# A change to a kernel

A Trainium2 kernel in Tile for eight cores. Each change is traced through the code before it is run; then its result is given, and at the end why.

## The inputs

From the reference program:

~~~python
D_MODEL = 1024
BATCH = 1
SEQ = 1024
DEPTH = 1
CHUNK = 64
HEAD_DIM = 64
RWKV_WIDTH = D_MODEL // 2
ATT_WIDTH = D_MODEL - RWKV_WIDTH
MIX_WIDTH = RWKV_WIDTH + ATT_WIDTH
RWKV_HEADS = RWKV_WIDTH // HEAD_DIM
ATT_HEADS = ATT_WIDTH // HEAD_DIM
KV_HEADS = 2
GROUP = ATT_HEADS // KV_HEADS
KV_WIDTH = KV_HEADS * HEAD_DIM
WINDOW = 128
WINDOW_CHUNKS = WINDOW // CHUNK
DECAY_LORA = 32
ICLR_LORA = 32
VALUE_LORA = 32
GATE_LORA = 96
D_FF = 2816
CONV_WIDTH = 3
N_ATT_COLS = ATT_WIDTH + 2 * KV_WIDTH
N_RWKV_COLS0 = 3 * RWKV_WIDTH + DECAY_LORA + ICLR_LORA + GATE_LORA
N_RWKV_COLS = N_RWKV_COLS0 + VALUE_LORA
N_IN0 = N_ATT_COLS + N_RWKV_COLS0
N_IN = N_ATT_COLS + N_RWKV_COLS
RMS_EPS = 1e-6
LNX_EPS = 64e-5
NEG_INF = -1e30
kernel_name = "hybrid_rwkv7_swa_sink_convffn_adaln"
~~~

The reference program's inputs, by name, type and shape, before any split over the cores:

~~~text
x: bfloat16 [1, 1024, 1024]
c: bfloat16 [1, 1024]
ada_w: bfloat16 [1, 1024, 6144]
ada_b: bfloat16 [1, 6144]
norm_mix_g: bfloat16 [1, 1024]
norm_ffn_g: bfloat16 [1, 1024]
w_in0: bfloat16 [1024, 2464]
w_in: bfloat16 [0, 1024, 2496]
shift_mu0: bfloat16 [1696]
shift_mu: bfloat16 [0, 1728]
rwkv_w0: bfloat16 [1, 512]
rwkv_w_up: bfloat16 [1, 32, 512]
rwkv_a0: bfloat16 [1, 512]
rwkv_a_up: bfloat16 [1, 32, 512]
rwkv_v0: bfloat16 [0, 512]
rwkv_v_up: bfloat16 [0, 32, 512]
rwkv_g_up: bfloat16 [1, 96, 512]
rwkv_k_k: bfloat16 [1, 512]
rwkv_k_a: bfloat16 [1, 512]
rwkv_r_k: bfloat16 [1, 8, 64]
rwkv_lnx_g: bfloat16 [1, 512]
rwkv_lnx_b: bfloat16 [1, 512]
attn_q_gain: bfloat16 [1, 64]
attn_k_gain: bfloat16 [1, 64]
attn_sinks: bfloat16 [1, 8]
w_out: bfloat16 [1, 1024, 1024]
ffn_w_up: bfloat16 [1, 1024, 5632]
ffn_conv_w: bfloat16 [1, 3, 5632]
ffn_conv_b: bfloat16 [1, 5632]
ffn_w_down: bfloat16 [1, 2816, 1024]
~~~

## The kernel

This version passes the check below. Parts that the changes do not touch are left out, as marked.

~~~python
import math
import ml_dtypes
import numpy as np
import concourse.bass as bass
import concourse.tile as tile
from concourse import mybir
from concourse.libnrt import logical_to_physical_core_id
from concourse.replica_groups import PhysicalAddress, get_dma_mask_from_physical
BF = mybir.dt.bfloat16
F32 = mybir.dt.float32
U8 = mybir.dt.uint8
ACT = mybir.ActivationFunctionType
OP = mybir.AluOpType
GROUPS = [list(range(8))]
E05 = math.exp(-0.5)
REF = 32.0 * E05
NEG = -1e30
def input_shard_spec():
    s = ("core_a", "core_b", "hbm")
    return {
        "x": (None, s, None),
        "ada_w": (None, None, s),
# ... lines 23 to 54 left out
def kernel(tc, ins, outs):
    nc = tc.nc
    V, A, G, T, SP = nc.vector, nc.scalar, nc.gpsimd, nc.tensor, nc.sync
# ... lines 58 to 66 left out
    with es:
        keep = es.enter_context(tc.sbuf_pool(name="keep", bufs=1))
        wp = es.enter_context(tc.sbuf_pool(name="wp", bufs=1))
        ps = es.enter_context(tc.psum_pool(name="ps", bufs=4))
        def after(a, b, kind=mybir.DependencyClass.Sync):
            tc.add_manual_dep(a.ins, b.ins.name, mybir.DependencyInfo(kind, mybir.DependencyReason.DATA), reason="order")
        NOSYNC = mybir.DependencyClass.NoSync
        def bank(dt=F32):
            return ps.tile([128, 512 if dt == F32 else 1024], dt, name="b", tag="b")
        def abank(dt=F32):
            return ps.tile([128, 512 if dt == F32 else 1024], dt, name="a", tag="a", bufs=2)
        def cbank(dt=F32):
            return ps.tile([128, 512 if dt == F32 else 1024], dt, name="c", tag="c", bufs=1)
        def gbank(dt=F32):
            return ps.tile([128, 512 if dt == F32 else 1024], dt, name="g", tag="g", bufs=1)
        p1 = tc.sbuf_pool(name="p1", bufs=1)
        p1p = p1.__enter__()
        pe = tc.sbuf_pool(name="pe", bufs=1, side="right")
        pep = pe.__enter__()
        adaw = pep.tile([128, 8, 768], BF, name="adaw")
        wr = pep.tile([128, 8, 3, 64], BF, name="wr")
        xall = pep.tile([128, 4, 8, 256], BF, name="xall")
        xs = pep.tile([128, 1024], BF, name="xs")
        xsT = pep.tile([128, 8, 128], BF, name="xsT")
        junk = pep.tile([128, 1024], BF, name="junk")
        wl = pep.tile([128, 8, 160], BF, name="wl")
        hown = pep.tile([128, 8, 192], BF, name="hown")
        wa = pep.tile([128, 8, 768], BF, name="wa")
        hT = pep.tile([128, 8, 1088], BF, name="hT")
        xo = p1p.tile([128, 1024], BF, name="xo")
        SP.dma_start(out=xo[:], in_=x[0])
        A.preload_act_table_set("natural_log_exp_and_others")
        crow = p1p.tile([16, 128], BF, name="crow")
        A.dma_start(out=crow[0:8, :], in_=ins["c"][0, :].rearrange("(k p) -> k p", p=128))
        A.dma_start(out=crow[8:16, :], in_=ins["norm_mix_g"][0, :].rearrange("(k p) -> k p", p=128))
        adav = ins["ada_w"][0].rearrange("(k p) n -> p k n", p=128)
        cons = keep.tile([128, 576], BF, name="cons")
        A.dma_start(out=cons[:], in_=cst_d[:])
        adab = p1p.tile([6, 128], BF, name="adab")
        A.dma_start(out=adab[:], in_=ins["ada_b"][0, :].rearrange("(j p) -> j p", p=128))
# ... lines 107 to 110 left out
        def load_wr(m):
            return SP.dma_start(out=wr[:, :, m, :], in_=wv[:, :, bass.ds(pid * 64 + (768 + 512 * m), 64)])
        load_wr(1)
        NR = 8
        prow = p1p.tile([NR, 128], BF, name="prow")
        V.memset(prow[:], 0.0)
        def dup(eng, row, ap, prow=prow):
            return eng.dma_start(out=prow[row:row + 1, :].rearrange("o (t c) -> o t c", t=2),
                          in_=ap.unsqueeze(0).unsqueeze(0).to_broadcast([1, 2, 64]))
        mu = ins["shift_mu0"]
        R_W0, R_A0, R_KK, R_MR, R_MK, R_MV, R_ML, R_MG = range(8)
        R_KA, R_RK, R_LG, R_LB, R_QG, R_KG = range(6)
        prow2 = p1p.tile([6, 128], BF, name="prow2")
        G.dma_start(out=prow[R_MR:R_MR + 3, :].rearrange("m (t c) -> m t c", t=2),
                    in_=mu[0:1536].rearrange("(m c) -> m c", m=3)[:, bass.ds(pid * 64, 64)].unsqueeze(1).to_broadcast([3, 2, 64]))
        dup(G, R_ML, mu[1536:1600])
        G.dma_start(out=prow[R_MG:R_MG + 1, 0:96], in_=mu[1600:1696].unsqueeze(0))
# ... lines 128 to 130 left out
        lup = p1p.tile([128, 2, 64], BF, name="lup")
        V.memset(lup[0:64], 0.0)
        G.dma_start(out=lup[0:32, 0, :], in_=ins["rwkv_w_up"][0])
        G.dma_start(out=lup[32:64, 1, :], in_=ins["rwkv_a_up"][0])
        dup(G, R_W0, ins["rwkv_w0"][0, :])
        dup(G, R_A0, ins["rwkv_a0"][0, :])
        dup(G, R_KK, ins["rwkv_k_k"][0, :])
        ident = cons[:, 0:128]
        oblk = cons[:, 128:256]
        cmat = cons[:, 256:384]
        ones = cons[:, 384:512]
        i64 = cons[:, 512:576]
        ident32 = keep.tile([128, 128], F32, name="ident32")
        V.tensor_copy(out=ident32[:], in_=ident)
        refp = keep.tile([128, 5], F32, name="refp")
        for i, val in enumerate((REF, -REF, 64e-5, 1e-6, 1.0)):
            G.memset(refp[:, i:i + 1], val)
        wb = cbank()
        def warm(n, behind=None):
            for i in range(n):
                t = T.matmul(wb[:], ident, cons[:, 0:512], start=True, stop=True)
                if behind is not None and i == 0:
                    after(t, behind, NOSYNC)
            return t
        pb = abank(BF)
        T.transpose(pb[:, 0:16], crow[:], ident[0:16, 0:16])
        cT = keep.tile([128, 16], F32, name="cT")
        V.tensor_copy(out=cT[:], in_=pb[:, 0:16])
        cth = p1p.tile([128, 8], F32, name="cth")
        A.activation(out=cth[:], in_=cT[:, 0:8], func=ACT.Exp, scale=-1.0)
        V.tensor_scalar(out=cth[:], in0=cth[:], scalar1=1.0, scalar2=None, op0=OP.add)
        V.reciprocal(out=cth[:], in_=cth[:])
        csil = p1p.tile([128, 8], BF, name="csil")
        V.tensor_tensor(out=csil[:], in0=cth[:], in1=cT[:, 0:8], op=OP.mult)
        ss = p1p.tile([128, 1], F32, name="ss")
        A.activation(out=junk[:], in_=xo[:], func=ACT.Square, accum_out=ss[:])
        A.activation(out=ss[:], in_=ss[:], func=ACT.Ln, scale=1.0 / 1024, bias=refp[:, 3:4])
        rst_i = A.activation(out=ss[:], in_=ss[:], func=ACT.Exp, scale=-0.5)
        V.tensor_scalar(out=xs[:], in0=xo[:], scalar1=ss[:, 0:1], scalar2=None, op0=OP.mult)
        pt = bank(BF)
        for k in range(8):
            T.transpose(pt[:, 128 * k:128 * k + 128], xs[:, 128 * k:128 * k + 128], ident)
        V.tensor_copy(out=xsT[:], in_=pt[:].rearrange("p (k t) -> p k t", k=8))
        xoT = keep.tile([128, 8, 130], F32, name="xoT")
        pt = bank(BF)
        for k in range(8):
            xol = T.transpose(pt[:, 128 * k:128 * k + 128], xo[:, 128 * k:128 * k + 128], ident)
        A.copy(out=xoT[:, :, 2:130], in_=pt[:].rearrange("p (k t) -> p k t", k=8))
        pa = abank()
        for j in range(6):
            for k in range(8):
                t_ = T.matmul(pa[:, j:j + 1], adaw[:, k, 128 * j:128 * j + 128], csil[:, k:k + 1],
                              start=(k == 0), stop=(k == 7))
                after(t_, xol, NOSYNC)
        m6 = p1p.tile([128, 6], F32, name="m6")
        V.tensor_copy(out=m6[:], in_=pa[:, 0:6])
        pa2 = abank()
        w1_ = warm(7, T.transpose(pa2[0:6, 0:128], m6[:], ident32[:]))
        m6r = keep.tile([6, 128], F32, name="m6r")
        m6i = V.tensor_tensor(out=m6r[:], in0=pa2[0:6, 0:128], in1=adab[:], op=OP.add)
        pp = abank(BF)
        after(T.transpose(pp[:, 0:NR], prow[:], ident[0:NR, 0:NR]), w1_, NOSYNC)
        prm = keep.tile([128, 32], F32, name="prm")
        V.tensor_copy(out=prm[:, 0:NR], in_=pp[:, 0:NR])
        def P(i):
            return prm[:, i:i + 1]
        V.tensor_scalar(out=prm[:, 16:21], in0=prm[:, R_MR:R_MG + 1], scalar1=-1.0, scalar2=1.0, op0=OP.mult, op1=OP.add)
        M1 = {R_MR: 16, R_MK: 17, R_MV: 18, R_ML: 19, R_MG: 20}
        V.tensor_scalar(out=prm[:, 21:23], in0=prm[:, R_W0:R_A0 + 1], scalar1=0.5, scalar2=None, op0=OP.mult)
        HW0, HA0 = P(21), P(22)
        mall = keep.tile([48, 128], F32, name="mall")
        with tc.collective(replica_groups=GROUPS, shared_outs=[mall[:], xall[:]], sems=5) as cc:
            def gather(q):
                return cc.remote_dma_broadcast_einops(xall[:, q], xsT[:, 2 * q:2 * q + 2, :].rearrange("p k t -> p (k t)"),
                                                      remote_sem=cc.sems[q], repeat="R p f -> S p R f")
# ... lines 206 to 215 left out
        mod = keep.tile([128, 48], F32, name="mod")
        modi = V.tensor_copy(out=mod[:], in_=pm[:, 0:48])
        SH1, SC1, G1, SH2, SC2, G2 = [mod[:, 8 * s:8 * s + 8] for s in range(6)]
        gs1 = keep.tile([128, 8], F32, name="gs1")
        V.scalar_tensor_tensor(out=gs1[:], in0=SC1, scalar=1.0, in1=cT[:, 8:16], op0=OP.add, op1=OP.mult)
        G.memset(hT[:, :, 0:64], 0.0)
        htm = []
        for k in range(8):
            o = hT[:, k, 64:1088].rearrange("p (r t) -> p r t", r=8)
            i = xall[:, k // 2, :, 128 * (k % 2):128 * (k % 2) + 128]
            if k in (3, 5):
                A.activation(out=o, in_=i, func=ACT.Identity, scale=gs1[:, k:k + 1], bias=SH1[:, k:k + 1])
            else:
                htm.append(V.tensor_scalar(out=o, in0=i, scalar1=gs1[:, k:k + 1], scalar2=SH1[:, k:k + 1],
                                           op0=OP.mult, op1=OP.add))
        late = [load_wr(0), load_wr(2)]
        msk = p1p.tile([128, 1024], U8, name="msk")
        late.append(SP.dma_start(out=msk[:], in_=msk_d[:]))
        late.append(SP.dma_start(out=wa[:], in_=wv[:, :, 0:768]))
        late.append(SP.dma_start(out=wl[:, :, 64:160], in_=wv[:, :, 2368:2464]))
        gup = p1p.tile([96, 64], BF, name="gup")
        late.append(SP.dma_start(out=gup[:], in_=ins["rwkv_g_up"][0]))
        amk = p1p.tile([128, 192], BF, name="amk")
        late.append(SP.dma_start(out=amk[:], in_=am_d[bass.ds(pid, 1), :, :].rearrange("o p c -> p (o c)")))
        snk = p1p.tile([128, 8], BF, name="snk")
        late.append(SP.dma_start(out=snk[:], in_=ins["attn_sinks"][0, :].partition_broadcast(128)))
        wout = wp.tile([128, 8, 1024], BF, name="wout")
        late.append(SP.dma_start(out=wout[:], in_=ins["w_out"][0].rearrange("(k p) n -> p k n", p=128)))
        flg = keep.tile([128, 1], F32, name="flg")
        late.append(SP.dma_start(out=flg[:], in_=fl_d[bass.ds(pid, 1), :, :].rearrange("o p c -> p (o c)")))
        cw = ins["ffn_conv_w"]
        frow = keep.tile([128, 2, 128], BF, name="frow")
        V.memset(frow[:], 0.0)
        late.append(SP.dma_start(out=frow[0:44, 0, :], in_=ins["ffn_conv_b"][0, :].rearrange("(f p) -> f p", p=128)))
        late.append(SP.dma_start(out=frow[64:108, 0, :], in_=cw[0, 0, :].rearrange("(f p) -> f p", p=128)))
        late.append(SP.dma_start(out=frow[0:44, 1, :], in_=cw[0, 1, :].rearrange("(f p) -> f p", p=128)))
        late.append(SP.dma_start(out=frow[64:108, 1, :], in_=cw[0, 2, :].rearrange("(f p) -> f p", p=128)))
        g2row = keep.tile([8, 128], BF, name="g2row")
        late.append(SP.dma_start(out=g2row[:], in_=ins["norm_ffn_g"][0, :].rearrange("(k p) -> k p", p=128)))
        for d in late:
            after(d, modi)
        tanh_set = A.preload_act_table_set("exp_and_others")
        after(tanh_set, rst_i, NOSYNC)
        after(V.tensor_copy(out=lup[64:128], in_=lup[0:64]), htm[0], NOSYNC)
        def proj(w_of_k, b, ks, behind=None):
            for k in ks:
                for h in range(2):
                    pl_ = T.matmul(b[64 * h:64 * h + 64, :], w_of_k(k), hT[:, k, 64 + 512 * h:576 + 512 * h],
                                   start=(k == 0), stop=(k == 7))
                    if behind:
                        after(pl_, behind, NOSYNC)
            return pl_
        blkr = (bank(), bank(), bank())
        wlkr = (wl[:, :, 0:64], wr[:, :, 1, :], wr[:, :, 0, :])
        for n, ks in ((0, (0, 1)), (1, (0, 1)), (0, (2, 3)), (1, (2, 3)), (0, (4, 5)), (0, (6, 7)), (1, (4, 5, 6, 7)), (2, range(5))):
            prl = proj(lambda k: wlkr[n][:, k, :], blkr[n], ks)
        vbank = cbank()
        last = [None]
        def shift(b, mi, dt=BF):
            st = p1p.tile([128, 514], BF, name=f"st{mi}", tag="st", bufs=2)
            sti = A.activation(out=st[:, 1:513], in_=b[:], func=ACT.Copy, scale=P(mi))
            if mi == R_MV:
                after(sti, pti, NOSYNC)
            V.memset(st[0:64, 0:1], 0.0)
            V.tensor_copy(out=st[64:128, 0:1], in_=st[0:64, 512:513])
            p = p1p.tile([128, 512], dt, name=f"p{mi}")
            if mi == R_MV:
                return b, st, p
            last[0] = V.scalar_tensor_tensor(out=p[:], in0=b[:], scalar=P(M1[mi]), in1=st[:, 0:512], op0=OP.mult, op1=OP.add)
            return p
        pl = shift(blkr[0], R_ML)
        th = p1p.tile([128, 512], BF, name="th")
# ... lines 288 to 290 left out
        def lora(wi, src):
            b = abank()
            for h in (0, 64):
                lol = T.matmul(b[h:h + 64, :], lup[h:h + 64, wi, :], src[h:h + 64, :], start=True, stop=True)
                after(lol, prl, NOSYNC)
            return b, lol
        pw, _ = lora(0, th)
        pal, lol = lora(1, pl)
        prl = proj(lambda k: wr[:, k, 0, :], blkr[2], (5, 6, 7), lol)
        kkr = p1p.tile([128, 512], BF, name="kkr")
        V.tensor_scalar(out=kkr[:], in0=pk[:], scalar1=P(R_KK), scalar2=None, op0=OP.mult)
        ksq = p1p.tile([128, 512], BF, name="ksq")
        G.tensor_tensor(out=ksq[:], in0=kkr[:], in1=kkr[:], op=OP.mult)
        pn = bank()
        pnl = T.matmul(pn[:], oblk, ksq[:], start=True, stop=True)
        after(pnl, prl, NOSYNC)
        pr = shift(blkr[2], R_MR)
        pp2 = abank(BF)
        after(T.transpose(pp2[:, 0:6], prow2[:], ident[0:6, 0:6]), prl, NOSYNC)
        prm2 = keep.tile([128, 16], F32, name="prm2")
        after(V.tensor_copy(out=prm2[:, 0:6], in_=pp2[:, 0:6]), pki, NOSYNC)
        def P2(i):
            return prm2[:, i:i + 1]
        V.tensor_scalar(out=prm2[:, 8:9], in0=P2(R_KA), scalar1=0.5, scalar2=None, op0=OP.mult)
        V.tensor_scalar(out=prm2[:, 9:10], in0=P2(R_KA), scalar1=-0.5, scalar2=1.0, op0=OP.mult, op1=OP.add)
        V.scalar_tensor_tensor(out=prm2[:, 10:11], in0=P2(R_QG), scalar=0.125, in1=P2(R_KG), op0=OP.mult, op1=OP.mult)
        HKA, FKA = P2(8), P2(9)
        pvl_ = proj(lambda k: wr[:, k, 2, :], vbank, range(8), pnl)
        tw = p1p.tile([128, 512], F32, name="tw", tag="f0", bufs=1)
        twi = A.activation(out=tw[:], in_=pw[:], func=ACT.Tanh, scale=0.5, bias=HW0)
        V.tensor_scalar(out=tw[:], in0=tw[:], scalar1=-0.5 * E05, scalar2=-0.5 * E05, op0=OP.mult, op1=OP.add)
        ta = p1p.tile([128, 512], BF, name="ta")
        tai = A.activation(out=ta[:], in_=pal[:], func=ACT.Tanh, scale=0.5, bias=HA0)
        rset = p1p.tile([128, 512], BF, name="rset")
        V.memset(rset[:], 1.0)
        V.memset(rset[:].rearrange("p (c t) -> p c t", c=8)[:, :, 0:1], 0.0)
        cum = p1p.tile([128, 512], F32, name="cum", tag="f1", bufs=1)
        V.tensor_tensor_scan(out=cum[:], data0=rset[:], data1=tw[:], initial=0.0, op0=OP.mult, op1=OP.add)
        Pt = p1p.tile([128, 8, 68], BF, name="Pt")
        G.memset(Pt[:, :, 3:4], math.exp(REF))
        cum8 = cum[:].rearrange("p (c t) -> p c t", c=8)
        Pc = p1p.tile([128, 8], F32, name="Pc")
        iP = p1p.tile([128, 512], BF, name="iP")
        log_set = A.preload_act_table_set("natural_log_exp_and_others")
        rn = p1p.tile([128, 512], F32, name="rn", tag="f2", bufs=1)
        lni = A.activation(out=rn[:], in_=pn[:], func=ACT.Ln)
        A.activation(out=iP[:], in_=cum[:], func=ACT.Exp, scale=-1.0, bias=refp[:, 1:2])
        A.activation(out=rn[:], in_=rn[:], func=ACT.Exp, scale=-1.0)
        A.activation(out=Pt[:, :, 4:68], in_=cum8, func=ACT.Exp, bias=refp[:, 0:1])
        pti = A.activation(out=Pc[:], in_=cum8[:, :, 63], func=ACT.Exp)
        for t in (thi, twi, tai):
            after(log_set, t, NOSYNC)
        after(lni, log_set, NOSYNC)
        pvb, pvs, pv = shift(vbank, R_MV)
        AR = p1p.tile([128, 2, 512], BF, name="AR")
        s8 = lambda t: t[:].rearrange("p (c t) -> p c t", c=8)
        nega = p1p.tile([128, 512], BF, name="nega")
        V.tensor_scalar(out=nega[:], in0=ta[:], scalar1=-0.5, scalar2=-0.5, op0=OP.mult, op1=OP.add)
        bt = p1p.tile([128, 512], BF, name="bt")
        V.tensor_tensor(out=nega[:], in0=nega[:], in1=kkr[:], op=OP.mult)
        V.tensor_tensor(out=nega[:], in0=nega[:], in1=iP[:], op=OP.mult)
        V.tensor_tensor(out=AR[:, 0, :].rearrange("p (c t) -> p c t", c=8), in0=s8(kkr), in1=Pt[:, :, 3:67], op=OP.mult)
        V.scalar_tensor_tensor(out=bt[:], in0=rn[:], scalar=1e24, in1=nega[:], op0=OP.min, op1=OP.mult)
        V.tensor_tensor(out=AR[:, 1, :].rearrange("p (c t) -> p c t", c=8), in0=s8(pr), in1=Pt[:, :, 4:68], op=OP.mult)
        k2 = p1p.tile([128, 512], BF, name="k2")
        ta2 = p1p.tile([128, 512], BF, name="ta2")
        G.tensor_scalar(out=ta2[:], in0=ta[:], scalar1=HKA, scalar2=FKA, op0=OP.mult, op1=OP.add)
        G.tensor_tensor(out=k2[:], in0=pk[:], in1=ta2[:], op=OP.mult)
        kt = p1p.tile([128, 512], BF, name="kt")
        kti = G.tensor_tensor(out=kt[:], in0=k2[:], in1=iP[:], op=OP.mult)
        rk = p1p.tile([128, 512], BF, name="rk")
        after(G.tensor_tensor(out=rk[:], in0=pr[:], in1=k2[:], op=OP.mult), kti, NOSYNC)
        G.tensor_scalar(out=rk[:], in0=rk[:], scalar1=P2(R_RK), scalar2=None, op0=OP.mult)
        V.tensor_copy(out=hown[:], in_=hT[:, :, bass.ds(pid * 128, 192)])
        bq = abank()
        for a in range(4):
            for k in range(8):
                ql_ = T.matmul(bq[:, 128 * a:128 * a + 128], wa[:, k, 128 * a:128 * a + 128],
                               hown[:, k, 64:192], start=(k == 0), stop=(k == 7))
                after(ql_, pvl_, NOSYNC)
        Q = [slice(0, 64), slice(64, 128)]
        GB = p1p.tile([128, 8, 2, 64], BF, name="GB")
        GK = p1p.tile([128, 8, 2, 64], BF, name="GK")
        M0 = p1p.tile([128, 8, 64], BF, name="M0")
        for t in (GB, GK, M0):
            V.memset(t[:], 0.0)
        mk1 = msk[:, 0:512].rearrange("p (c t) -> p c t", c=4)
        mk2 = msk[:, 512:1024].rearrange("p (c t) -> p c t", c=8)
# ... lines 379 to 382 left out
        mk14 = msk[:, 0:512].rearrange("p (c a t) -> p c a t", c=4, a=2)
        bm = [bank(), bank()]
        bs = [bank(), bank()]
        for h in range(2):
            for _, cl, e in hsubs(h):
                T.matmul(bm[h][Q[e], 64 * cl:64 * cl + 64], AR[Q[h], 0, tsl(cl, e)], bt[Q[h], tsl(cl, e)], start=True, stop=True)
            for _, cl, e in hsubs(h):
                matl = T.matmul(bs[h][Q[e], 128 * cl:128 * cl + 128], bt[Q[h], tsl(cl, e)], AR[Q[h], :, tsl(cl, e)],
                         start=True, stop=True)
            V.copy_predicated(out=M0[:, 4 * h:4 * h + 4, :], mask=mk2[:, 0:4, :],
                              data=bm[h][:, 0:256].rearrange("p (c t) -> p c t", c=4))
            gbi = V.copy_predicated(out=GB[:, 4 * h:4 * h + 4, 0, :], mask=mk14[:, :, 0, :],
                              data=bs[h][:].rearrange("p (c a t) -> p c a t", c=4, a=2)[:, :, 0, :])
        bkv = abank()
        for k in range(8):
            kvl_ = T.matmul(bkv[:, 0:192], wa[:, k, 512:640], hown[:, k, :], start=(k == 0), stop=(k == 7))
            after(kvl_, matl, NOSYNC)
        MR = p1p.tile([128, 8, 3, 64], BF, name="MR", tag="MR", bufs=2)
        pin = lambda a, b: (after(a, b, NOSYNC), a)[1]
        inv0 = V.tensor_tensor(out=MR[:, :, 2, :], in0=GB[:, :, 0, :], in1=i64.unsqueeze(1).to_broadcast([128, 8, 64]), op=OP.add)
        sql = []
        def square(h, m, mt, dst, both=True):
            b = bank()
            for _, cl, e in hsubs(h):
                c = 4 * h + cl
                q_ = T.matmul(b[Q[e], 128 * cl:128 * cl + 64], mt(Q[e], c), m(Q[e], c), start=True, stop=True)
                if both:
                    T.matmul(b[Q[e], 128 * cl + 64:128 * cl + 128], m(Q[e], c), mt(Q[e], c), start=True, stop=True)
            ev = A.copy if h == 0 else V.tensor_copy
            n_ = 2 if both else 1
            sql.append(q_)
            return ev(out=dst[:, 4 * h:4 * h + 4, 0:n_, :], in_=b[:].rearrange("p (c a t) -> p c a t", c=4, a=2)[:, :, 0:n_, :])
        mev = [square(h, lambda q, c: M0[q, c, :], lambda q, c: GB[q, c, 0, :], MR) for h in range(2)]
        pin(inv0, mev[1])
        after(V.scalar_tensor_tensor(out=pv[:], in0=pvb[:], scalar=P(M1[R_MV]), in1=pvs[:, 0:512], op0=OP.mult, op1=OP.add), gbi, NOSYNC)
        def incl(vb):
            for h in range(2):
                pin(V.copy_predicated(out=GB[:, 4 * h:4 * h + 4, 1, :], mask=mk14[:, :, 1, :],
                                  data=bs[h][:].rearrange("p (c a t) -> p c a t", c=4, a=2)[:, :, 1, :]), vb)
        TM = p1p.tile([128, 8, 3, 64], BF, name="TM")
        X = p1p.tile([128, 8, 128], BF, name="X")
        def time_major(h, pb_, ab):
            b = cbank(BF)
            for cl in range(4):
                t1 = slice(128 * cl, 128 * cl + 128)
                for n, src in enumerate((AR[Q[h], 0, t1], bt[Q[h], t1], kt[Q[h], t1], pv[Q[h], t1])):
                    o = 256 * cl + 64 * n
                    pin(T.transpose(b[:, o:o + 64], src, ident[Q[h], Q[h]]), pb_)
            src = b[:].rearrange("p (c n t) -> p c n t", c=4, n=4)
            pin(A.copy(out=X[:, 4 * h:4 * h + 4, 0:64], in_=src[:, :, 0, :]), ab)
            pin(A.copy(out=TM[:, 4 * h:4 * h + 4, :, :], in_=src[:, :, 1:4, :]), ab)
        qT = p1p.tile([128, 4, 128], BF, name="qT")
        A.copy(out=qT[:], in_=bq[:].rearrange("p (a t) -> p a t", a=4))
        asq = p1p.tile([128, 704], BF, name="asq")
        A.activation(out=asq[:, 0:512], in_=bq[:], func=ACT.Square)
        A.activation(out=asq[:, 512:704], in_=bkv[:, 0:192], func=ACT.Square)
        bgo = gbank()
        for k in range(8):
            bgl_ = T.matmul(bgo[0:96, 0:129], wl[:, k, 64:160], hown[:, k, 63:192], start=(k == 0), stop=(k == 7))
            after(bgl_, sql[1], NOSYNC)
        gst = p1p.tile([96, 128], BF, name="gst")
        A.activation(out=gst[:], in_=bgo[0:96, 0:128], func=ACT.Copy, scale=prm[0:96, R_MG:R_MG + 1])
        gl = p1p.tile([96, 128], F32, name="gl")
        V.scalar_tensor_tensor(out=gl[:], in0=bgo[0:96, 1:129], scalar=prm[0:96, 20:21], in1=gst[:], op0=OP.mult, op1=OP.add)
        after(A.activation(out=gl[:], in_=gl[:], func=ACT.Exp, scale=-1.0), lni, NOSYNC)
        A.activation(out=gl[:], in_=gl[:], func=ACT.Ln, bias=refp[0:96, 4:5])
        gso = p1p.tile([96, 128], BF, name="gso")
        A.activation(out=gso[:], in_=gl[:], func=ACT.Exp, scale=-1.0)
        gall = p1p.tile([96, 8, 128], BF, name="gall")
        with tc.collective(replica_groups=GROUPS, shared_outs=[gall[:]], sems=1) as cc:
            n_ = cc.remote_dma_broadcast_einops(gall[:], gso[:], remote_sem=cc.sems[0], repeat="R p f -> S p R f")
            cc.wait_inc(cc.sems[0], n_, acquire=[gall[:]])
        va = p1p.tile([96, 128], BF, name="va")
        vb = p1p.tile([96, 128], BF, name="vb")
        an = p1p.tile([128, 200], F32, name="an")
        def values(pb_, ab):
            for j, t_ in enumerate((va, vb)):
                for k in range(8):
                    pin(T.matmul(bkv[0:96, 192 + 128 * j:320 + 128 * j], hown[:, k, 96 * j:96 * j + 96], wa[:, k, 640:768],
                                 start=(k == 0), stop=(k == 7)), pb_)
            pin(A.copy(out=va[:], in_=bkv[0:96, 192:320]), ab)
            pin(A.copy(out=vb[:], in_=bkv[0:96, 320:448]), ab)
        def norms(pb_, ab):
            ban = abank()
            for a in range(4):
                pin(T.matmul(ban[:, 2 * a:2 * a + 2], asq[:, 128 * a:128 * a + 128], oblk[:, ::64], start=True, stop=True), pb_)
            pin(T.matmul(ban[:, 8:200], oblk, asq[:, 512:704], start=True, stop=True), pb_)
            pin(A.activation(out=an[:], in_=ban[:, 0:200], func=ACT.Ln, scale=1.0 / 64, bias=refp[:, 3:4]), ab)
            A.activation(out=an[:], in_=an[:], func=ACT.Exp, scale=-0.5)
        def akv(pb_, ab):
            b = cbank()
            for h, cl, e in subs:
                c = 4 * h + cl
                pin(T.matmul(b[Q[e], 64 * c:64 * c + 64], GK[Q[e], c, 0, :], TM[Q[e], c, 2, :], start=True, stop=True), pb_)
            pin(A.copy(out=X[:, :, 64:128], in_=b[:].rearrange("p (c t) -> p c t", c=8)), ab)
        def mat1(dst, src, h, pb_, vb):
            b = cbank()
            for _, cl, e in hsubs(h):
                pin(T.matmul(b[Q[e], 128 * cl:128 * cl + 128], src[Q[h], tsl(cl, e)], AR[Q[h], :, tsl(cl, e)],
                             start=True, stop=True), pb_)
            pin(V.copy_predicated(out=dst[:, 4 * h:4 * h + 4, :, :].rearrange("p c a t -> p c (a t)"), mask=mk1,
                                  data=b[:].rearrange("p (c t) -> p c t", c=4)), vb)
        nsnk = p1p.tile([128, 8], F32, name="nsnk")
        pin(V.tensor_scalar(out=nsnk[:], in0=snk[:], scalar1=-1.0, scalar2=None, op0=OP.mult), inv0)
        mx = p1p.tile([128, 8], F32, name="mx")
        nmx = p1p.tile([128, 8], F32, name="nmx")
        den = p1p.tile([128, 8], F32, name="den")
        es_ = p1p.tile([128, 8], F32, name="es_")
        prb = p1p.tile([128, 8, 192], BF, name="prb")
        def score_mm(a, b_, pb_, get=None):
            s = slice(64 * b_, 64 * b_ + 64)
            b = (get or abank)()
            pin(T.matmul(b[:, 0:384].rearrange("p (i t) -> p i t", i=2), ident, amk[:].unsqueeze(1).to_broadcast([128, 2, 192]),
                         start=True, stop=False), pb_)
            for i in range(2):
                sl_ = T.matmul(b[:, 192 * i:192 * i + 192], qT[s, 2 * a + i, :], kT[s, a, :], start=False, stop=(i == 1))
            return b, sl_
        def scores(a, b_, b, vb):
            hs = slice(4 * a + b_, 4 * a + 4, 2)
            pin(V.tensor_reduce(out=mx[:, hs], in_=b[:, 0:384].rearrange("p (i t) -> p i t", i=2), axis=mybir.AxisListType.X, op=OP.max), vb)
            V.scalar_tensor_tensor(out=nmx[:, hs], in0=mx[:, hs], scalar=-1.0, in1=an[:, hs], op0=OP.mult, op1=OP.mult)
            V.tensor_tensor(out=nmx[:, hs], in0=nmx[:, hs], in1=nsnk[:, hs], op=OP.min)
            for i in range(2):
                g = 4 * a + 2 * i + b_
                A.activation(out=prb[:, g, :], in_=b[:, 192 * i:192 * i + 192], func=ACT.Exp, bias=nmx[:, g:g + 1],
                             scale=an[:, g:g + 1], accum_out=den[:, g:g + 1])
        def normalise(a, vb):
            h4 = slice(4 * a, 4 * a + 4)
            pin(V.tensor_tensor(out=es_[:, h4], in0=nmx[:, h4], in1=nsnk[:, h4], op=OP.subtract), vb)
            A.activation(out=es_[:, h4], in_=es_[:, h4], func=ACT.Exp)
            pin(V.tensor_tensor(out=den[:, h4], in0=den[:, h4], in1=es_[:, h4], op=OP.add), vb)
            V.reciprocal(out=den[:, h4], in_=den[:, h4])
            for g in range(4 * a, 4 * a + 4):
                n_ = V.tensor_scalar(out=prb[:, g, :], in0=prb[:, g, :], scalar1=den[:, g:g + 1], scalar2=None, op0=OP.mult)
            return n_
        kT = p1p.tile([128, 2, 192], BF, name="kT")
        def keys(b_, vb):
                pin(V.scalar_tensor_tensor(out=kT[Q[b_], b_, :], in0=bkv[Q[b_], 0:192], scalar=prm2[Q[b_], 10:11], in1=an[Q[b_], 8:200],
                                           op0=OP.mult, op1=OP.mult), vb)
                pin(V.tensor_copy(out=kT[Q[1 - b_], b_, :], in_=kT[Q[b_], b_, :]), vb)
        sb = []
        for n in range(1, 6):
            Mn = p1p.tile([128, 8, 3, 64], BF, name="MR", tag="MR", bufs=2)
            if n < 5:
                nev = [square(h, lambda q, c: MR[q, c, 0, :], lambda q, c: MR[q, c, 1, :], Mn, n < 4) for h in range(2)]
            bt_ = [gbank(), bank()]
            tev = []
            for h in range(2):
# ... lines 531 to 539 left out
                else:
                    tev.append(V.tensor_tensor(out=Mn[:, 4:8, 2, :], in0=src, in1=MR[:, 4:8, 2, :], op=OP.add))
            if n == 1:
                incl(mev[1])
# ... lines 544 to 558 left out
        Xc = p1p.tile([128, 8, 128], BF, name="Xc")
        for h in range(2):
            b = bank()
            for _, cl, e in hsubs(h):
                c = 4 * h + cl
# ... lines 564 to 569 left out
        GT = p1p.tile([128, 8, 64], BF, name="GT")
        HZ = p1p.tile([128, 8, 2, 64], F32, name="HZ")
        V.memset(HZ[:, :, 0, :], 0.0)
        bs = [bank(), bank()]
        bh = [bank(), bank()]
        v4 = lambda b, lo: b[:, lo:lo + 256].rearrange("p (c t) -> p c t", c=4)
        for e in range(2):
            for h in range(2):
                T.matmul(bs[e][Q[h], 0:256].rearrange("p (c t) -> p c t", c=4), i64[Q[e], :],
                         i64[Q[e], :].unsqueeze(1).to_broadcast([64, 4, 64]), start=True, stop=False)
                for cl in range(4):
                    T.matmul(bs[e][Q[h], 64 * cl:64 * cl + 64], Xc[Q[e], 4 * h + cl, 0:64], TM[Q[e], 4 * h + cl, 0, :],
                             start=False, stop=(cl == 3))
            A.copy(out=GT[:, e::2, :], in_=v4(bs[e], 0))
        for e in range(2):
# ... lines 585 to 589 left out
            V.tensor_tensor(out=HZ[:, e::2, 1, :], in0=v4(bh[e], 0),
                            in1=Pc[:, e::2].unsqueeze(2).to_broadcast([128, 4, 64]), op=OP.mult)
        Z = p1p.tile([128, 8, 2, 64], BF, name="Z")
        for i in (0, 4):
            V.tensor_copy(out=Z[:, i, 0, :], in_=i64)
            V.memset(Z[:, i, 1, :], 0.0)
        ZE = p1p.tile([128, 2, 2, 64], BF, name="ZE")
        ET = p1p.tile([128, 64], BF, name="ET")
        SS = p1p.tile([128, 2, 64], BF, name="SS")
        QT = p1p.tile([128, 8, 64], BF, name="QT")
        y1 = p1p.tile([128, 512], F32, name="y1", tag="f0", bufs=1)
        W = p1p.tile([128, 512], BF, name="W")
        def step(i):
            b = bank()
            p = slice(0, 64) if i == 7 else slice(0, 128)
            for h in range(1 if i == 7 else 2):
                m_ = T.matmul(b[Q[h], 0:128], GT[Q[h], i, :], Z[Q[h], i, :, :], start=True, stop=True)
            v_ = V.scalar_tensor_tensor(out=ZE[p, i // 4, :, :] if i % 4 == 3 else Z[p, i + 1, :, :],
                                   in0=b[p, 0:128].rearrange("p (a t) -> p a t", a=2),
                                   scalar=Pc[p, i:i + 1], in1=HZ[p, i, :, :], op0=OP.mult, op1=OP.add)
            return m_, v_
        def qt(e):
            b = (cbank, bank)[e]()
            for h in range(2):
                for cl in range(4):
                    T.matmul(b[Q[h], 64 * cl:64 * cl + 64], Xc[Q[e], 4 * h + cl, 0:64], GB[Q[e], 4 * h + cl, 1, :],
                             start=True, stop=True)
            V.tensor_tensor(out=QT[:, e::2, :], in0=v4(b, 0),
                            in1=AR[:, 1, :].rearrange("p (c t) -> p c t", c=8)[:, e::2, :], op=OP.add)
            for h in range(2):
                for cl in range(4):
# ... lines 621 to 624 left out
        for j in range(4):
            step(j)
            m_, v_ = step(4 + j)
            if j == 0:
                bb = cbank()
                pin(T.matmul(bb[:], oblk, rk[:], start=True, stop=True), m_)
                bon = p1p.tile([128, 512], BF, name="bon")
                pin(A.copy(out=bon[:], in_=bb[:]), v_)
                G.tensor_tensor(out=bon[:], in0=bon[:], in1=pv[:], op=OP.mult)
                G.tensor_scalar(out=bon[:], in0=bon[:], scalar1=P2(R_LB), scalar2=None, op0=OP.add)
            if j == 1:
                sb.append(score_mm(1, 0, m_, gbank)[0])
# ... lines 637 to 645 left out
        for h, i in [(h, i) for i in range(8) for h in range(2) if 8 * h + i > 3]:
            bwl = T.matmul(bw[Q[h], 64 * i:64 * i + 64], Z[Q[h], i, 0, :], QT[Q[h], i, :], start=True, stop=True)
        b = bank(BF)
        T.transpose(b[Q[1], 0:64], ZE[Q[1], 0, 0, :], ident[Q[1], Q[1]])
        T.transpose(b[Q[0], 0:64], ZE[Q[0], 1, 0, :], ident[Q[0], Q[0]])
        V.tensor_copy(out=ET[:], in_=b[:, 0:64])
        b = bank()
        T.matmul(b[Q[0], 0:64], ET[Q[0], :], ZE[Q[0], 0, 1, :], start=True, stop=True)
        V.tensor_tensor(out=SS[Q[1], 0, :], in0=b[Q[0], 0:64], in1=ZE[Q[0], 1, 1, :], op=OP.add)
        A.copy(out=W[:, 256:512], in_=bw[:, 256:512])
        wl_ = A.copy(out=W[Q[1], 0:256], in_=bw[Q[1], 0:256])
        T.matmul(b[Q[1], 0:64], ET[Q[1], :], SS[Q[1], 0, :], start=True, stop=True)
        ssl = V.tensor_tensor(out=SS[Q[1], 1, :], in0=b[Q[1], 0:64], in1=ZE[Q[1], 0, 1, :], op=OP.add)
        scores(1, 1, sb[3], v_)
        prl_ = normalise(1, ssl)
        by = bank()
        yb = p1p.tile([128, 512], BF, name="yb")
        ysq = p1p.tile([128, 512], BF, name="ysq")
        rv = p1p.tile([128, 512], F32, name="rv", tag="f1", bufs=1)
        rvb = p1p.tile([128, 512], BF, name="rvb")
        HC = (slice(0, 256), slice(256, 512))
# ... lines 667 to 678 left out
        sg = p1p.tile([128, 512], BF, name="sg")
        pin(A.copy(out=sg[:], in_=bg[:]), wl_)
        G.tensor_tensor(out=bon[:], in0=bon[:], in1=sg[:], op=OP.mult)
        bcs, bvs = [bank(), bank()], [gbank(), bank()]
        for c in range(2):
            ybl = V.tensor_tensor(out=yb[:, HC[c]], in0=by[:, HC[c]], in1=y1[:, HC[c]], op=OP.add)
        bcls = []
        for c in range(2):
            bcl = T.matmul(bcs[c][:, 0:256], cmat, yb[:, HC[c]], start=True, stop=True)
            bcls.append(bcl)
            A.activation(out=ysq[:, HC[c]], in_=bcs[c][:, 0:256], func=ACT.Square, scale=0.125)
        for c in range(2):
            gnl = T.matmul(bvs[c][:, 0:256], oblk, ysq[:, HC[c]], start=True, stop=True)
            A.activation(out=rv[:, HC[c]], in_=bvs[c][:, 0:256], func=ACT.Ln, bias=refp[:, 2:3])
            A.activation(out=rvb[:, HC[c]], in_=rv[:, HC[c]], func=ACT.Exp, scale=-0.5)
        pab = p1p.tile([96, 2, 2, 4, 128], BF, name="pab")
# ... lines 695 to 710 left out
        oH = keep.tile([128, 12, 2], BF, name="oH")
        V.tensor_copy(out=oH[:, 0:4, :], in_=bo[:].rearrange("p (a t) -> p a t", a=4)[:, :, 126:128])
        oT = keep.tile([128, 4, 130], BF, name="oT")
        A.copy(out=oT[:, :, 2:130], in_=bo[:].rearrange("p (a t) -> p a t", a=4))
        z = p1p.tile([128, 512], BF, name="z")
        ysend = keep.tile([64, 8, 130], BF, name="ysend")
# ... lines 717 to 725 left out
        V.tensor_copy(out=ysend[:, 1:8, 0:2], in_=ysend[:, 0:7, 128:130])
        pe.__exit__(None, None, None)
        w1 = es.enter_context(tc.sbuf_pool(name="w1", bufs=1, side="right", reuse_waits="tile"))
        NFT = 22
        NU1, ND1 = 8, 4
# ... lines 731 to 733 left out
        def load_up(pool, behind=None):
            q = len(wup)
            t = pool.tile([128, 8, 2, 256], BF, name=f"wup{q}")
            for g in range(2):
                d = SP.dma_start(out=t[:, :, g, :], in_=wuv[:, :, g, 256 * q:256 * q + 256])
                if behind:
                    after(d, behind)
            wup.append(t)
        def load_dn(pool, behind=None):
            q = len(wdn)
            t = pool.tile([128, 2, 1024], BF, name=f"wdn{q}")
            d = SP.dma_start(out=t[:], in_=wdv[:, 2 * q:2 * q + 2, :])
            if behind:
                after(d, behind)
            wdn.append(t)
        for q in range(NU1 - 1):
            load_up(w1)
        G.tensor_copy(out=oH[:, 4:12, :], in_=xoT[:, :, 128:130])
        oall = keep.tile([128, 8, 24], BF, name="oall")
# ... lines 753 to 758 left out
        G.tensor_copy(out=oT[:, :, 0:2], in_=prev_[:, 0:4, :])
        G.tensor_copy(out=xoT[:, :, 0:2], in_=prev_[:, 4:12, :])
# ... lines 761 to 764 left out
        fpm = keep.tile([128, 264], F32, name="fpm")
        pin(V.tensor_copy(out=fpm[:], in_=pt[:, 0:264]), ysl)
        CB = lambda f: fpm[:, f:f + 1]
        CW = lambda j, f: fpm[:, (64, 128, 192)[j] + f:(64, 128, 192)[j] + f + 1]
        gs2 = keep.tile([128, 8], F32, name="gs2")
        V.scalar_tensor_tensor(out=gs2[:], in0=SC2, scalar=1.0, in1=fpm[:, 256:264], op0=OP.add, op1=OP.mult)
        yall = keep.tile([64, 8, 130], BF, name="yall")
# ... lines 772 to 783 left out
        yT = keep.tile([128, 4, 130], BF, name="yT")
        yv = yall[:].rearrange("p (a b) f -> p b a f", b=2)
        yti = V.tensor_copy(out=yT[0:64], in_=yv[:, 0])
        V.tensor_copy(out=yT[64:128], in_=yv[:, 1])
        p1.__exit__(None, None, None)
        w2 = es.enter_context(tc.sbuf_pool(name="w2", bufs=1, reuse_waits="tile"))
        for what in "dddduddudduddud":
            if what == "u":
                load_up(w1 if len(wup) < NU1 else w2, yti)
            else:
                load_dn(w1 if len(wdn) < ND1 else w2, yti)
        p2 = es.enter_context(tc.sbuf_pool(name="p2", bufs=1, reuse_waits="tile"))
        xm = p2.tile([128, 8, 130], F32, name="xm")
        bms = abank()
        xqs = []
        for m in range(8):
# ... lines 800 to 806 left out
            xq = p2.tile([128, 130], BF, name=f"xq{m}")
# ... lines 808 to 813 left out
        rs = p2.tile([128, 130], F32, name="rs")
        A.activation(out=rs[:], in_=bms[:, 0:130], func=ACT.Ln, scale=1.0 / 1024, bias=refp[:, 3:4])
        rse = A.activation(out=rs[:], in_=rs[:], func=ACT.Exp, scale=-0.5)
        after(A.preload_act_table_set("silu_and_others"), rse, NOSYNC)
        h2 = p2.tile([128, 8, 130], BF, name="h2")
        sh2f = keep.tile([128, 8], F32, name="sh2f")
        after(V.tensor_scalar(out=sh2f[:], in0=SH2, scalar1=flg[:, 0:1], scalar2=None, op0=OP.mult), yti, NOSYNC)
        xn2 = p2.tile([128, 8, 130], F32, name="xn2")
# ... lines 822 to 829 left out
        gT = p2.tile([128, NFT, 128], BF, name="gT")
        ring = [0]
        def ubank():
            ring[0] += 1
            return (bank, abank, bank, bank, abank, bank, gbank)[ring[0] % 7]()
        def up_mm(b, f, g, k):
            T.matmul(b[:, 0:130], wup[f // 2][:, k, g, 128 * (f % 2):128 * (f % 2) + 128], h2[:, k, :], start=(k == 0), stop=(k == 7))
        def up_act(bs, f):
            acc = []
            for g in range(2):
                b = bs[g]
                fi = 22 * g + f
                t = p2.tile([128, 128], F32, name=f"t{g}", tag=f"t{g}", bufs=3)
# ... lines 843 to 846 left out
            sl = p2.tile([128, 128], F32, name="sl", tag="sl", bufs=3)
            A.activation(out=sl[:], in_=acc[0][:], func=ACT.Silu)
            (V if f >= NFT - 2 else G).tensor_tensor(out=gT[:, f, :], in0=sl[:], in1=acc[1][:], op=OP.mult)
        def down_mm(o, m, f, t=slice(0, 128), first=True, last=True):
            return T.matmul(o, wdn[f // 2][:, f % 2, 128 * m:128 * m + 128], gT[:, f, t], start=(f == 0 and first), stop=(f == NFT - 1 and last))
        FIRST, LAG = 2, 5
# ... lines 853 to 876 left out
        xf = p2.tile([128, 8, 128], BF, name="xf")
        pieces = []
        PIECES = ((0, 2, 0, 128), (2, 4, 0, 128), (4, 6, 0, 128), (6, 8, 0, 64), (6, 8, 64, 128))
        for lo_, hi, r0, r1 in PIECES:
# ... lines 881 to 895 left out
            piece = p2.tile([r1 - r0, n_], BF, name=f"piece{lo_}_{r0}")
            A.copy(out=piece[:], in_=pt[0:r1 - r0, 0:n_])
            pieces.append(piece)
        whole = {lo_: p2.tile([128, 8, 128 * (hi - lo_)], BF, name=f"got{lo_}") for lo_, hi, r0, r1 in PIECES if r0 == 0}
# ... lines 900 to 913 left out
~~~

## The check

Each version is built for the chip and then run in the instruction-level simulator with its race detector on. The run must end, and the outputs must be finite and agree with the reference within bounds. A version can fail by a data race, a semaphore race, a deadlock, NaN or inf, wrong values, a read of memory that it has not written, or a refusal by the build. The simulator fills memory that was never written with NaN and refuses most reads of bytes that still belong to an earlier tile. Tile gives a tile its slot at its first write; tiles of one tag take their slots in the order in which the code first writes them, while other ready work may be reordered; a deadlock over slots is found when the kernel is built.

## Change 1, to the kernel above

~~~diff
--- before.py
+++ after.py
@@ -257,6 +257,9 @@
         tanh_set = A.preload_act_table_set("exp_and_others")
         after(tanh_set, rst_i, NOSYNC)
         after(V.tensor_copy(out=lup[64:128], in_=lup[0:64]), htm[0], NOSYNC)
+        rset = p1p.tile([128, 512], BF, name="rset")
+        G.memset(rset[:], 1.0)
+        G.memset(rset[:].rearrange("p (c t) -> p c t", c=8)[:, :, 0:1], 0.0)
         def proj(w_of_k, b, ks, behind=None):
             for k in ks:
                 for h in range(2):
@@ -302,8 +305,9 @@
         ksq = p1p.tile([128, 512], BF, name="ksq")
         G.tensor_tensor(out=ksq[:], in0=kkr[:], in1=kkr[:], op=OP.mult)
         pn = bank()
-        pnl = T.matmul(pn[:], oblk, ksq[:], start=True, stop=True)
-        after(pnl, prl, NOSYNC)
+        for i in range(4):
+            pnl = T.matmul(pn[:, 2 * i:2 * i + 2], ksq[:, 128 * i:128 * i + 128], oblk[:, ::64], start=True, stop=True)
+            after(pnl, prl, NOSYNC)
         pr = shift(blkr[2], R_MR)
         pp2 = abank(BF)
         after(T.transpose(pp2[:, 0:6], prow2[:], ident[0:6, 0:6]), prl, NOSYNC)
@@ -321,36 +325,38 @@
         V.tensor_scalar(out=tw[:], in0=tw[:], scalar1=-0.5 * E05, scalar2=-0.5 * E05, op0=OP.mult, op1=OP.add)
         ta = p1p.tile([128, 512], BF, name="ta")
         tai = A.activation(out=ta[:], in_=pal[:], func=ACT.Tanh, scale=0.5, bias=HA0)
-        rset = p1p.tile([128, 512], BF, name="rset")
-        V.memset(rset[:], 1.0)
-        V.memset(rset[:].rearrange("p (c t) -> p c t", c=8)[:, :, 0:1], 0.0)
+        nega = p1p.tile([128, 512], BF, name="nega")
+        A.activation(out=nega[:], in_=ta[:], func=ACT.Copy, scale=-0.5, bias=-0.5)
+        G.tensor_tensor(out=nega[:], in0=nega[:], in1=kkr[:], op=OP.mult)
         cum = p1p.tile([128, 512], F32, name="cum", tag="f1", bufs=1)
-        V.tensor_tensor_scan(out=cum[:], data0=rset[:], data1=tw[:], initial=0.0, op0=OP.mult, op1=OP.add)
+        cumi = V.tensor_tensor_scan(out=cum[:], data0=rset[:], data1=tw[:], initial=0.0, op0=OP.mult, op1=OP.add)
+        rn = p1p.tile([128, 8], F32, name="rn")
+        rnb = p1p.tile([128, 8], BF, name="rnb")
+        after(V.reciprocal(out=rn[:], in_=pn[:, 0:8]), cumi, NOSYNC)
+        V.tensor_scalar(out=rnb[:], in0=rn[:], scalar1=1e24, scalar2=None, op0=OP.min)
+        rnp = bank()
+        for i in range(4):
+            for h in range(2):
+                T.matmul(rnp[64 * h:64 * h + 64, 128 * i:128 * i + 128], rnb[:, 2 * i + h:2 * i + h + 1].to_broadcast([128, 64]), ident, start=True, stop=True)
         Pt = p1p.tile([128, 8, 68], BF, name="Pt")
         G.memset(Pt[:, :, 3:4], math.exp(REF))
         cum8 = cum[:].rearrange("p (c t) -> p c t", c=8)
         Pc = p1p.tile([128, 8], F32, name="Pc")
         iP = p1p.tile([128, 512], BF, name="iP")
-        log_set = A.preload_act_table_set("natural_log_exp_and_others")
-        rn = p1p.tile([128, 512], F32, name="rn", tag="f2", bufs=1)
-        lni = A.activation(out=rn[:], in_=pn[:], func=ACT.Ln)
-        A.activation(out=iP[:], in_=cum[:], func=ACT.Exp, scale=-1.0, bias=refp[:, 1:2])
-        A.activation(out=rn[:], in_=rn[:], func=ACT.Exp, scale=-1.0)
+        iPi = A.activation(out=iP[:], in_=cum[:], func=ACT.Exp, scale=-1.0, bias=refp[:, 1:2])
         A.activation(out=Pt[:, :, 4:68], in_=cum8, func=ACT.Exp, bias=refp[:, 0:1])
         pti = A.activation(out=Pc[:], in_=cum8[:, :, 63], func=ACT.Exp)
         for t in (thi, twi, tai):
-            after(log_set, t, NOSYNC)
-        after(lni, log_set, NOSYNC)
+            after(iPi, t, NOSYNC)
+        log_set = A.preload_act_table_set("natural_log_exp_and_others")
+        after(log_set, pti, NOSYNC)
         pvb, pvs, pv = shift(vbank, R_MV)
         AR = p1p.tile([128, 2, 512], BF, name="AR")
         s8 = lambda t: t[:].rearrange("p (c t) -> p c t", c=8)
-        nega = p1p.tile([128, 512], BF, name="nega")
-        V.tensor_scalar(out=nega[:], in0=ta[:], scalar1=-0.5, scalar2=-0.5, op0=OP.mult, op1=OP.add)
         bt = p1p.tile([128, 512], BF, name="bt")
-        V.tensor_tensor(out=nega[:], in0=nega[:], in1=kkr[:], op=OP.mult)
         V.tensor_tensor(out=nega[:], in0=nega[:], in1=iP[:], op=OP.mult)
         V.tensor_tensor(out=AR[:, 0, :].rearrange("p (c t) -> p c t", c=8), in0=s8(kkr), in1=Pt[:, :, 3:67], op=OP.mult)
-        V.scalar_tensor_tensor(out=bt[:], in0=rn[:], scalar=1e24, in1=nega[:], op0=OP.min, op1=OP.mult)
+        V.tensor_tensor(out=bt[:], in0=rnp[:], in1=nega[:], op=OP.mult)
         V.tensor_tensor(out=AR[:, 1, :].rearrange("p (c t) -> p c t", c=8), in0=s8(pr), in1=Pt[:, :, 4:68], op=OP.mult)
         k2 = p1p.tile([128, 512], BF, name="k2")
         ta2 = p1p.tile([128, 512], BF, name="ta2")
@@ -363,7 +369,7 @@
         G.tensor_scalar(out=rk[:], in0=rk[:], scalar1=P2(R_RK), scalar2=None, op0=OP.mult)
         V.tensor_copy(out=hown[:], in_=hT[:, :, bass.ds(pid * 128, 192)])
         bq = abank()
-        for a in range(4):
+        for a in range(2):
             for k in range(8):
                 ql_ = T.matmul(bq[:, 128 * a:128 * a + 128], wa[:, k, 128 * a:128 * a + 128],
                                hown[:, k, 64:192], start=(k == 0), stop=(k == 7))
@@ -393,10 +399,12 @@
                               data=bm[h][:, 0:256].rearrange("p (c t) -> p c t", c=4))
             gbi = V.copy_predicated(out=GB[:, 4 * h:4 * h + 4, 0, :], mask=mk14[:, :, 0, :],
                               data=bs[h][:].rearrange("p (c a t) -> p c a t", c=4, a=2)[:, :, 0, :])
+        for a in range(2, 4):
+            for k in range(8):
+                ql_ = T.matmul(bq[:, 128 * a:128 * a + 128], wa[:, k, 128 * a:128 * a + 128],
+                               hown[:, k, 64:192], start=(k == 0), stop=(k == 7))
+                after(ql_, matl, NOSYNC)
         bkv = abank()
-        for k in range(8):
-            kvl_ = T.matmul(bkv[:, 0:192], wa[:, k, 512:640], hown[:, k, :], start=(k == 0), stop=(k == 7))
-            after(kvl_, matl, NOSYNC)
         MR = p1p.tile([128, 8, 3, 64], BF, name="MR", tag="MR", bufs=2)
         pin = lambda a, b: (after(a, b, NOSYNC), a)[1]
         inv0 = V.tensor_tensor(out=MR[:, :, 2, :], in0=GB[:, :, 0, :], in1=i64.unsqueeze(1).to_broadcast([128, 8, 64]), op=OP.add)
@@ -435,16 +443,19 @@
         A.copy(out=qT[:], in_=bq[:].rearrange("p (a t) -> p a t", a=4))
         asq = p1p.tile([128, 704], BF, name="asq")
         A.activation(out=asq[:, 0:512], in_=bq[:], func=ACT.Square)
+        for k in range(8):
+            kvl_ = T.matmul(bkv[:, 0:192], wa[:, k, 512:640], hown[:, k, :], start=(k == 0), stop=(k == 7))
+            after(kvl_, sql[1], NOSYNC)
         A.activation(out=asq[:, 512:704], in_=bkv[:, 0:192], func=ACT.Square)
         bgo = gbank()
         for k in range(8):
             bgl_ = T.matmul(bgo[0:96, 0:129], wl[:, k, 64:160], hown[:, k, 63:192], start=(k == 0), stop=(k == 7))
-            after(bgl_, sql[1], NOSYNC)
+            after(bgl_, kvl_, NOSYNC)
         gst = p1p.tile([96, 128], BF, name="gst")
         A.activation(out=gst[:], in_=bgo[0:96, 0:128], func=ACT.Copy, scale=prm[0:96, R_MG:R_MG + 1])
         gl = p1p.tile([96, 128], F32, name="gl")
         V.scalar_tensor_tensor(out=gl[:], in0=bgo[0:96, 1:129], scalar=prm[0:96, 20:21], in1=gst[:], op0=OP.mult, op1=OP.add)
-        after(A.activation(out=gl[:], in_=gl[:], func=ACT.Exp, scale=-1.0), lni, NOSYNC)
+        after(A.activation(out=gl[:], in_=gl[:], func=ACT.Exp, scale=-1.0), log_set, NOSYNC)
         A.activation(out=gl[:], in_=gl[:], func=ACT.Ln, bias=refp[0:96, 4:5])
         gso = p1p.tile([96, 128], BF, name="gso")
         A.activation(out=gso[:], in_=gl[:], func=ACT.Exp, scale=-1.0)
~~~

### Trace

1. The hunks in order.
   - `rset` and its two memsets move up and go from V to G.
   - `pn` becomes four matmuls into columns 0 to 7, with `ksq` stationary and `oblk[:, ::64]` moving.
   - `nega` is formed by A (Copy, scale -0.5, bias -0.5), then by a G multiply. `rn` becomes [128, 8] F32, `rnb` [128, 8] BF is new, and `rnp = bank()` is a new tile of tag "b" written by eight matmuls. The Ln/Exp pair on `rn` goes, with `lni`. `log_set` now follows `pti`, and `iPi` follows the tanhs.
   - `bt` reads `rnp` from PSUM.
   - The `bq` groups split: a = 0, 1 stay early and a = 2, 3 come after `matl`.
   - The `bkv` K matmuls move after `sql[1]`. `bgl_` is pinned behind `kvl_`, and the Exp on `gl` behind `log_set`.

2. `rset`: is every byte written before the scan? `G.memset(rset[:], 1.0)` fills [128, 512], and the strided memset then zeroes columns 0, 64, ..., 448. Both instructions write the same tile, and Tile makes the second wait for the first, so the second lands over the first. The consumer is `cumi` on V, a tracked cross-engine read. The tile is SBUF, legal for G, and the name has one allocation now that the later one is deleted.

3. `pn` shapes. For i = 0, lhsT is `ksq[:, 0:128]` (K = 128, M = 128), rhs is [128, 2], and out is `pn[:, 0:2]`. For i = 3, lhsT is `ksq[:, 384:512]` and out is `pn[:, 6:8]`. Columns 0 to 7 are covered on all 128 partitions, exactly what `pn[:, 0:8]` reads. Each matmul is its own start/stop group. The Trainium skill's PSUM page says `first_mm` clears bits of the bank and not data, so earlier columns survive.

4. Are the values the same? `proj` writes sequence half h to partitions 64h to 64h+63, so column 128i+t of `ksq` holds token 128i+t of both halves. The names and the `norms` use take `oblk` as two 64-blocks of ones (its data comes from `cst_d`, whose contents are not printed). Column 0 then sums partitions 0 to 63 and column 64 sums 64 to 127, so `pn[t, 2i+h]` is the norm of half h, token 128i+t.

5. The spread back. For i = 0, h = 1, lhsT is `rnb[:, 1:2]` repeated 64 times and rhs is `ident`. Output row m, column n is the sum over k of rnb[k, 1]·ident[k, n], that is rnb[n, 1], landing at `rnp[64:128, 0:128]`. For i = 3, h = 0 it is `rnb[:, 6]` to `rnp[0:64, 384:512]`. Eight blocks of 64 by 128 cover [128, 512] once. This matches the layout of `nega`.

6. Is a zero-step stationary operand legal? The TensorE page of the Trainium skill gives the fast weight load a column step range of -1,023 to 1,024, which includes 0, and states no ban. The output start partitions are 0 and 64, the column positions `proj` also uses. All operands are bf16 with K = 128, so different row tiles never meet in the bank.

7. Can the identity product make NaN? An infinite `rn` times 0 would, but `V.tensor_scalar(out=rnb[:], in0=rn[:], scalar1=1e24, ..., op0=OP.min)` caps it first, and 1e24 fits bf16. Is the rounding harmful? The old 1/pn came from Ln then Exp in F32; the new one is a reciprocal rounded to bf16, about 2^-9 relative. `bt` was already stored in bf16, so the added error is of the same size.

8. `bt`: V reads one PSUM input (`rnp`) and one SBUF input, within the one-PSUM-input rule. `nega` is written by A, then in place by G with `kkr`, then by V with `iP`: (-0.5·ta - 0.5)·kkr·iP, as before. G touches only SBUF here.

9. Copy with `bias=-0.5`: could the build want a bias tile? Other activations with a nonzero bias take it from `refp` or a column. ScalarE admits immediate scale and bias, and its tables page notes that Copy gets special operand handling. No printed line refuses it; some doubt stays.

10. Tag "b", 4 slots. First writes run `blkr[0]`, `blkr[1]`, `blkr[2]`, `pn`, `rnp`, `bm[0]`, `bs[0]`, `bm[1]`, `bs[1]`. `rnp` needs a slot that `blkr[0]` gives up once its R_ML shift has read it, well before the scan. `bm[0]` can take that of `blkr[1]` once the pk shift is done; `bs[0]` and `bm[1]` take those of `blkr[2]` (after `pr`) and `pn` (after the reciprocal); `bs[1]` that of `rnp` after `bt`. Its matmuls read `bt` anyway, so no new cycle arises. From the squares on, two slots of `bs` are held until `incl`, as before the change.

11. Tag "a", 2 slots: `pw`, `pal`, `pp2`, `bq`, `bkv`, then `ban` and the scores. No printed `abank` lies between the call for `bkv` and its later first write, so the order holds. The slot needs only `pp2` read by the `prm2` copy.

12. `bq`: groups a = 2, 3 wait for `matl`, which needs `bt` and `AR` but nothing from `bq`. `qT` and `asq` read `bq` after all four groups in program order. The columns 0:256 and 256:512 are disjoint, and each group opens with start at k = 0. Could a late group clear an open one? They are in program order on PE over one tile, and MATMULs execute in issue order; finished groups keep their data.

13. `bkv`: `sql` has two entries after `mev`, so `sql[1]` exists. `kvl_` writes columns 0:192 before the Square into `asq[:, 512:704]`; `values` writes 192:448 later in the code. `bgl_` after `kvl_` after `sql[1]` is a chain, not a loop.

14. Activation tables. `iPi` follows `thi`, `twi` and `tai`, so it runs in `exp_and_others`, which holds both exp and tanh. `log_set` follows `pti`; Exp is in both sets, so an Exp on either side is safe. The first Ln after it is on `gl`, behind an Exp pinned to `log_set`. Could `pti` precede `tai`? `cum` waits on `twi` and the V work after it, while `pal` follows `pw` directly on PE; and the build adds a load where one is needed. No printed line still names `lni`; the left-out lines cannot be read for it.

15. Space: `rn` falls from 2 KiB to 32 bytes per partition and `rnb` adds 32 with padding, so nothing grows of note.

16. Weighing: no certain fault was found. The riskiest new access is the broadcast of `rnb` through PE into `rnp`; its coverage is closed by `rnp[64 * h:64 * h + 64, 128 * i:128 * i + 128]` over i < 4, h < 2, and its NaN risk by the min at 1e24. Residual doubts are the immediate bias on Copy and the zero-step weights at build. The forecast is a pass.

Verdict before the run: it passes the check (chance of passing: 80 in 100).

### Result

The version passed the check.

## Why change 1 passed

A near version read memory that it had not written, or went out of bounds:

~~~text
concourse.bass_interp.WorkerFailure: Worker process crashed during simulation: 1 (exit code 1), 2 (exit code 1), 3 (exit code 1), 4 (exit code 1), 5 (exit code 1), 6 (exit code 1), 7 (exit code 1), 8 (exit code 1)
Worker 1 raised RuntimeError: Attempt to read data for psum tensor a_575 (id: 23) accessed memory that's potentially conflicting with
- a_397 (line 77, id: 14)
(The other workers' errors are in this exception's `raised`, and on stderr.)
~~~

From that version to this one:

~~~diff
--- before.py
+++ after.py
@@ -444,8 +444,8 @@
         asq = p1p.tile([128, 704], BF, name="asq")
         A.activation(out=asq[:, 0:512], in_=bq[:], func=ACT.Square)
-        A.activation(out=asq[:, 512:704], in_=bkv[:, 0:192], func=ACT.Square)
         for k in range(8):
             kvl_ = T.matmul(bkv[:, 0:192], wa[:, k, 512:640], hown[:, k, :], start=(k == 0), stop=(k == 7))
             after(kvl_, sql[1], NOSYNC)
+        A.activation(out=asq[:, 512:704], in_=bkv[:, 0:192], func=ACT.Square)
         bgo = gbank()
         for k in range(8):
~~~

The move of the K matmuls is where the change could most easily have broken. `bkv = abank()` keeps its place, but its writers `T.matmul(bkv[:, 0:192], ...)` now wait on `sql[1]`, and `A.activation(out=asq[:, 512:704], in_=bkv[:, 0:192], func=ACT.Square)` reads the same columns. Tile derives a read's dependency from accesses traced earlier, and gives a tile its slot at its first write. In this version the loop stands before the Square: the slot and all 192 columns exist first, and the Square waits for k = 7.

The near version has the same lines with the Square above the loop. Its first traced access to `bkv` is then a read, with no earlier write to wait for. The message fits: a read of PSUM tensor `a_575` met memory still conflicting with `a_397`. Both carry the name that `abank` gives. That `a_575` is `bkv` follows from the diff: the Square is the only line that changes sides of the loop, and `bkv` is the `abank` tile that it reads. Which older `abank` tile `a_397` is, the message does not name. The slot half of the rule is in the check's text, and the refusal comes from the message.

The other rewrites, the `pn`/`rnp` path among them, ran with values inside the bounds.

The trace in hindsight. The forecast was right. Step 13 decided it: "`kvl_` writes columns 0:192 before the Square". Step 11 supports it, since no printed `abank` call falls between `bkv = abank()` and its first write. Step 16 ranks the `rnp` broadcast as riskiest, while the near run shows the order on `bkv` to be the fragile place.

One number is off: step 7's "about 2^-9 relative" understates bf16 rounding, whose bound is 2^-8; the conclusion stands. The step range that step 6 cites belongs to the fast weight load, which takes a full 128-column weight; the `rnb` load has 64 columns, so that range does not bear on it.

The pass settles, for build and simulator, the doubts in steps 6 and 9: zero-step weights and the immediate bias on Copy. A chip run is not run. Step 4 rested on the unprinted contents of `cst_d`, step 14 partly on left-out lines for `lni`.

To carry over. When matmuls into a PSUM tile are moved later in the code, check that every reader of those columns still stands after them, since a read traced first gets neither a slot nor a wait.
